# A change to a kernel

A Trainium2 kernel in raw Bass. Each change is traced through the code before it is run; then its result is given, and at the end why.

## The inputs

From the reference program:

~~~python
D_MODEL = 1024
BATCH = 1
SEQ = 256
DEPTH = 2
CHUNK = 64
Q_BLOCK = 128
PLE_DIM = 256
MLA_HEADS = 4
MLA_NOPE = 64
MLA_ROPE = 32
MLA_V = 64
MLA_Q_RANK = 192
MLA_KV_RANK = 128
ROPE_THETA = 10000.0
DIFF_HEADS = 4
DIFF_QK = 64
DIFF_V = 2 * DIFF_QK
SB_HEADS = 4
SB_D = 64
REL_BUCKETS = 32
REL_MAX_DIST = 128
N_EXPERTS = 16
N_GROUPS = 4
EXPERTS_PER_GROUP = N_EXPERTS // N_GROUPS
TOP_K = 2
D_EXPERT = 512
MLA_IN = MLA_Q_RANK + MLA_KV_RANK + MLA_ROPE
DIFF_IN = 2 * DIFF_HEADS * 2 * DIFF_QK + DIFF_HEADS * DIFF_V
SB_IN = 3 * SB_HEADS * SB_D
D_IN = MLA_IN + DIFF_IN + SB_IN
D_MIX = MLA_HEADS * MLA_V + DIFF_HEADS * DIFF_V + SB_HEADS * SB_D
DEEPNORM_ALPHA = (2 * DEPTH) ** 0.25
DEEPNORM_BETA = (8 * DEPTH) ** -0.25
EPS = 1e-5
NEG_INF = -1e30
GLA_HEADS = 4
GLA_DK = 128
GLA_DV = 128
GLA_QK = GLA_HEADS * GLA_DK
GLA_V = GLA_HEADS * GLA_DV
GLA_GATE_RANK = 16
GLA_GATE_NORM = 16.0
GLA_CHUNK = 64
GMLP_GROUPS = 4
GMLP_GROUP_CH = 128
GMLP_CHUNK = 128
MOBA_HEADS = 4
def setup_inputs(seed=0):
    out = dict(first_inputs(seed))
    for name, value in second_inputs(seed + 1).items():
        if name != "x":
            out[name + "_2"] = value
    return out
def setup_inputs(seed=0):
    import zlib
    import numpy as np
    out = dict(_drawn_inputs(seed))
    spreads = {}
    factors = {'mla_q_norm': 8.0,
     'mla_kv_norm': 4.767,
     'w_gate_up_2': 2.763,
     'b_gate_2': 7.772,
     'gla_norm_w_2': 27.333,
     'gmlp_ln_g_2': 51.629,
     'gmlp_ln_b_2': 48.596,
     'gmlp_b_s_2': 2.992}
    for name, (base, spread) in spreads.items():
        noise = np.random.default_rng([zlib.crc32(name.encode()), seed]).standard_normal(out[name].shape)
        drawn = base * np.exp(spread * noise) if base else spread * noise
        out[name] = __import__('jax').numpy.asarray(drawn.astype(out[name].dtype))
    for name, factor in factors.items():
        out[name] = (out[name] * factor).astype(out[name].dtype)
    return out
~~~

## The kernel

This version passes the check below. Parts that the changes do not touch are left out, as marked.

~~~python
from contextlib import ExitStack
import numpy as np
import concourse.mybir as mybir
F32 = mybir.dt.float32
F32R = mybir.dt.float32r
I32 = mybir.dt.int32
ALU = mybir.AluOpType
ACT = mybir.ActivationFunctionType
AX = mybir.AxisListType
P = 128
SLOTS = P // 2
GROUP = 4
# ... lines 13 to 169 left out
class Signals:
# ... lines 171 to 184 left out
    def landing(self, name, *label):
        return self.mark(name, *label, by=16)
    def also(self, name, *label):
        self.value[name, label] = self.count[name]
    def at(self, name, *label):
        return self.sem(name), self.value[name, label] if self.counted else 1
    def now(self, name):
        return self.sem(name), self.count.get(name, 0)
class Banks:
# ... lines 194 to 196 left out
    def restart(self):
        self.turn, self.former = 0, [()] * 8
    def hold(self, pe, label, banks, by):
        for sig, old in sorted({f for b in banks for f in self.former[b]}):
# ... lines 201 to 205 left out
    def take(self, pe, label, by, n=1, among=8):
        b = self.turn % among
        if b + n > among:
            b = 0
        self.turn = b + n
        return self.hold(pe, label, list(range(b, b + n)), by)
    def pairs(self):
        b = (self.turn + self.turn % 2) % 8
        self.turn = b + 4
        return b, (b + 2) % 8
    def wait_free(self, pe, bank):
        for sig, label in sorted({f for f in self.former[bank] if f}):
# ... lines 218 to 229 left out
def build(nc, a, out):
    with ExitStack() as ctx:
        def sb(name, shape, dt=F32):
# ... lines 233 to 236 left out
        sig = Signals(lambda name: ctx.enter_context(nc.semaphore(name)))
        banks = Banks(sig)
# ... lines 239 to 274 left out
        before = const[:, C_SBKEEP:C_SBKEEP + P]
# ... lines 276 to 374 left out
        def load_unit(sp, u):
# ... lines 376 to 387 left out
            sp.dma_start(u.whole, plan[u.u][1]).then_inc(*sig.landing(f"raw{u.raw}_loaded", u.u))
        def load_half(sp, u, half):
            ks = slice(4 * half, 4 * half + 4)
            sp.dma_start(u.whole[:, ks, :], plan[u.u][1][:, ks, :]).then_inc(*sig.landing(f"unit{u.u}_half{half}_loaded", u.u))
# ... lines 392 to 460 left out
        def project_T(pe, names, x, by, KC=KD, among=8, between=None, norm=None):
# ... lines 462 to 492 left out
        def project_T_wide(pe, names, x, by, KC=KD, among=8):
# ... lines 494 to 504 left out
        def project_rows(pe, label, names, n, x, by, among=8, at=None, between=None, norm=None, halfway=None):
# ... lines 506 to 510 left out
            for name in names:
# ... lines 512 to 514 left out
                if norm:
                    keep_clock(pe, banks.turn % among, 4)
# ... lines 517 to 562 left out
        def project_tiles(pe, names, x, by, among=8, norm=None):
            for name in names:
# ... lines 565 to 568 left out
                if norm:
                    keep_clock(pe, banks.turn % among, 4)
# ... lines 571 to 593 left out
        def rows_to_T(pe, label, first=0):
            for t in range(NT):
                keep_clock(pe, banks.turn % 4, 8 if t else first)
                turn_tile(pe, label, t)
        def turn_probs(pe, label, source, pairs, ok):
            pe.wait_ge(*ok)
            for i, b in enumerate(pairs):
                banks.hold(pe, f"{label} turn{i}", (b, b + 1), "dve_took" if i else "act_took")
# ... lines 602 to 604 left out
                last.then_inc(*sig.mark("ps", f"{label} turn{i}"))
# ... lines 606 to 613 left out
        def scores(pe, label, t, kq, at=None):
# ... lines 615 to 627 left out
        def rows_takes(e, feed, label, names, who, put, between=None):
# ... lines 629 to 764 left out
            dve.tensor_scalar(st[:, 0:4], st[:, 0:4], scale, None, ALU.mult).then_inc(*sig.mark(chain, f"{label} max"))
        def softmax_scalar(act, label, t, scale, st, dst, chain):
            view = score_view(banks.of(label), t)
            act.wait_ge(*sig.at(chain, f"{label} max"))
            for hd in range(4):
                last = act.activation(dst[:, hd, :], view[:, hd, :], ACT.Exp, bias=st[:, hd:hd + 1], scale=scale,
                                      accum_out=st[:, 4 + hd:5 + hd])
            last.then_inc(*sig.mark("act_took", label))
        def softmax_scale(dve, label, st, dst, n, chain):
            dve.wait_ge(*sig.at("act_took", label))
            dve.reciprocal(st[:, 8:12], st[:, 4:8]).then_inc(*sig.mark(chain))
            dve.wait_ge(*sig.now(chain))
            dve.tensor_tensor(dst, dst, bcast_last(st[:, 8:12], n), ALU.mult).then_inc(*sig.mark(chain, f"{label} probs"))
        def turn_takes(e, label, b, i, dst, put):
            e.wait_ge(*sig.at("ps", f"{label} turn{i}"))
            return put(dst[:, 2 * i:2 * i + 2, :], PS[:, b:b + 2, 0:384])
        def step(e, chain, ins, *label):
            ins.then_inc(*sig.mark(chain, *label))
            e.wait_ge(*sig.now(chain))
        pos_i = mem(3072, 2 * S).bitcast(I32).rearrange("p (a s) -> p a s", a=2)
        posk = mem(3072 + S, S)
        lam_in = mem(3584, 512).rearrange("p (j l n) -> p j l n", l=DEPTH, j=4)
        rw = mem(13312, KD * 16).rearrange("p (k e) -> p k e", k=KD)
        x_raw = mem(11264, KD * S).rearrange("p (k s) -> p k s", k=KD)
        posf = mem(4608, 512).rearrange("p (a s) -> p a s", a=2)
        ang, turns, red = mem(2048, 256), mem(2304, 256), (mem(2560, 256), mem(2816, 256))
        posq = small[:, 184:248].rearrange("p (t q) -> p t q", t=NT)
        past = tuple(v[:, c:c + 768].rearrange("p (q k) -> p q k", q=2) for v, c in (
            (opb_whole[0], 0), (opb_whole[1], 0), (opa_whole[0], 0), (opa_whole[0], 1024), (opa_whole[1], 0), (opa_whole[1], 1024),
            (arena, 11264), (arena, 12032)))
        bias_by_head = nc.dram_tensor("bias_by_head", (P, 4, 768), F32, kind="Internal").ap()
        def bias_landing(g):
            return (bias8.rearrange("p h k -> p (h k)") if g < 2 else mem(9216, 1536))[:, 768 * (g % 2):768 * (g % 2) + 768]
        TWO_PI = 6.283185307179586
        PI1 = 6.28125
        PI2 = float(np.float32(TWO_PI - PI1) - np.float32(np.float32(TWO_PI - PI1) % np.float32(2.0 ** -20)))
        PI3 = TWO_PI - PI1 - PI2
        MAGIC = 12582912.0
        def positions_sync(sp):
            for i, name in enumerate(("positions", "positions_2")):
                sp.dma_start(pos_i[:, i, :], a[name].rearrange("a s -> (a s)").partition_broadcast(P)).then_inc(
                    *sig.landing("positions_in", "all"))
        def tables_sync(sp):
            sp.dma_start(relb[:, :, :], a["bias_rows"]).then_inc(*sig.landing("tables_in"))
            sp.dma_start(const[:, C_COL:N_CONST], a["consts"][:, C_COL:N_CONST]).then_inc(*sig.landing("tables_in", "all"))
        def consts_sync(sp):
            sp.dma_start(const[:, 0:C_COL], a["consts"][:, 0:C_COL]).then_inc(*sig.landing("consts_in", "all"))
        def lambda_sync(sp):
            for j, n in enumerate(("q1", "k1", "q2", "k2")):
                sp.dma_start(lam_in[:, j, :, :].rearrange("p l n -> p (l n)"),
                             a["diff_lambda_" + n].rearrange("l n -> (l n)").partition_broadcast(P)).then_inc(
                    *sig.landing("small_in", "lambda"))
        def small_sync(sp):
            for dst, src in ((b1cols[:, :, 0], a["mla_q_norm"][:, 0:P]), (b1cols[0:64, :, 1], a["mla_q_norm"][:, P:Q_RANK]),
                             (b1cols[:, :, 2], a["mla_kv_norm"]), (b1cols[:, :, 3], a["diff_subln"]),
                             (b2cols[:, :, 4], a["gla_norm_w_2"])):
                sp.dma_start(dst, src.rearrange("l p -> p l")).then_inc(*sig.landing("small_in"))
            for l in range(DEPTH):
                sp.dma_start(b2cols[:, l, 0:4], a["b_gate_2"][l].rearrange("(c p) -> p c", p=P)).then_inc(
                    *sig.landing("small_in"))
            sp.dma_start(rb_row[:, :], a["router_b"].partition_broadcast(P)).then_inc(*sig.landing("small_in"))
            sp.dma_start(rw[:, :, :], a["router_w"].rearrange("(k p) e -> p k e", p=P)).then_inc(*sig.landing("small_in"))
            sp.dma_start(h[:, :, :], a["x"][0].rearrange("(t p) d -> p t d", p=P)).then_inc(*sig.landing("small_in", "all"))
        def tables_scalar(act):
            for g in range(4):
                name = f"bias {g}"
                act.wait_ge(*sig.at("ps", name))
                step(act, "act_took", act.activation(bias_landing(g).rearrange("p (q k) -> p q k", q=2),
                                                     PS[:, banks.of(name):banks.of(name) + 2, 0:384], ACT.Copy), name)
                act.dma_start(bias_by_head[:, g, :], bias_landing(g)).then_inc(*sig.landing("bias_out", "all"))
                yield
            act.wait_ge(*sig.at("bias_out", "all"))
            for j in range(4):
                act.dma_start(bias8[32 * j:32 * j + 32, :, :], bias_by_head[32 * j:32 * j + 16, :, :].rearrange(
                    "(h c) g (q k) -> (c g q) h k", h=4, q=2)).then_inc(*sig.landing("bias_in", "all"))
            yield
            sines(act, 0, red, "tab_dve")
            yield
            for l in range(DEPTH):
                act.wait_ge(*sig.at("tab_dve", f"lambda sums {l}"))
                act.activation(lam[:, l, 0:2], lam[:, l, 0:2], ACT.Exp).then_inc(*sig.mark("tab_act", f"lambda {l}"))
        def reduced_angles(dve, blk, ang, turns, red):
            c = "tab_dve"
            for part in range(2):
                r = red[part]
                step(dve, c, dve.tensor_scalar(turns, ang, 1.0 / TWO_PI, 0.25 * (1 - part), ALU.mult, ALU.add))
                step(dve, c, dve.tensor_scalar(turns, turns, MAGIC, None, ALU.add))
                step(dve, c, dve.tensor_scalar(turns, turns, MAGIC, None, ALU.subtract))
                yield
                step(dve, c, dve.scalar_tensor_tensor(r, turns, -PI1, ang, ALU.mult, ALU.add))
                step(dve, c, dve.scalar_tensor_tensor(r, turns, -PI2, r, ALU.mult, ALU.add))
                step(dve, c, dve.scalar_tensor_tensor(r, turns, -PI3, r, ALU.mult, ALU.add))
                yield
                if part == 0:
                    step(dve, c, dve.tensor_scalar(r, r, TWO_PI / 4, None, ALU.add))
                dve.tensor_scalar(r, r, 3.1415925, -3.1415925, ALU.min, ALU.max).then_inc(
                    *sig.mark(c, f"angle {blk}{part}"))
                yield
        def sines(act, blk, red, by):
            for part in range(2):
                act.wait_ge(*sig.at(by, f"angle {blk}{part}"))
                act.activation(rope_tab[:, 2 * blk + part, :], red[part], ACT.Sin,
                               scale=col(COL_SIGN) if part else 1.0).then_inc(*sig.mark("tab_act", f"rope {blk}"))
        def tables_vector(dve):
            c = "tab_dve"
            dve.wait_ge(*sig.at("positions_in", "all"))
            step(dve, c, dve.tensor_copy(posf, pos_i[:, :, :]))
            dve.tensor_copy(posk, posf[:, 0, :]).then_inc(*sig.mark(c, "positions"))
            yield
            dve.wait_ge(*sig.at("tables_in", "all"))
            step(dve, c, dve.tensor_tensor(relb[:, 0, :], relb[:, 0, :], relb[:, 1, :], ALU.subtract))
            dve.tensor_scalar(relb[:, 0, :], relb[:, 0, :], 8.0, None, ALU.mult).then_inc(*sig.mark(c, "bias steps"))
            yield
            dve.wait_ge(*sig.at("tab_pool", "positions"))
            for i in range(16):
                if i >= N_PAST and i % 4 == 0:
                    dve.wait_ge(*sig.at("ps", f"bias {(i - N_PAST) // 4}"))
                for t, k0, n in ((0, 0, P), (1, P, S)):
                    dve.scalar_tensor_tensor(past[i % N_PAST][:, :, k0:k0 + n], bcast_mid(posk[:, 0:n], 2), col(COL_STEP),
                                             bcast_last(posq[:, t, 2 * i:2 * i + 2], n), ALU.subtract, ALU.is_ge).then_inc(
                        *sig.mark(c, f"past {i}"))
                yield
            dve.wait_ge(*sig.at("small_in", "lambda"))
            for l in range(DEPTH):
                products = lam_in[:, 0::2, l, :]
                step(dve, c, dve.tensor_tensor(products, products, lam_in[:, 1::2, l, :], ALU.mult))
                dve.tensor_reduce(lam[:, l, 0:2], products, AX.X, ALU.add).then_inc(*sig.mark(c, f"lambda sums {l}"))
            yield
            step(dve, c, dve.tensor_scalar(ang, posf[:, 0, :], col(COL_INV1), None, ALU.mult))
            step(dve, c, dve.tensor_scalar(rope_tab[:, 3, :], posf[:, 1, :], col(COL_INV1 + 1), None, ALU.mult))
            halves = reduced_angles(dve, 0, ang, turns, red)
            take_steps(halves, 3)
            yield
            take_steps(halves, 5)
            yield
            dve.wait_ge(*sig.at("bias_in", "all"))
            for k0 in (64, 320):
                dve.tensor_tensor(bias8[0:64, :, k0:k0 + 64], bias8[0:64, :, k0:k0 + 64], bcast_mid(chunk_mask, 4),
                                  ALU.add).then_inc(*sig.mark(c, "bias"))
            yield
            for l in range(DEPTH):
                dve.wait_ge(*sig.at("tab_act", f"lambda {l}"))
                step(dve, c, dve.tensor_tensor(lam[:, l, 2:3], lam[:, l, 0:1], lam[:, l, 1:2], ALU.subtract))
                lam_init = 0.8 - 0.6 * float(np.exp(-0.3 * l))
                dve.tensor_scalar(lam[:, l, 3:4], lam[:, l, 2:3], lam_init, None, ALU.add).then_inc(*sig.mark(c, "lambdas"))
        def tables_gpsimd(pool):
            pool.wait_ge(*sig.at("tab_dve", "positions"))
            pool.wait_ge(*sig.now("mla_pool"))
            for c in range(4):
                for t in range(NT):
                    rows = slice(32 * c, 32 * c + 32)
                    of_block = posk[rows, P * t:P * t + P].rearrange("p (j x) -> p j x", j=4)[:, :, 8 * c:8 * c + 8]
                    step(pool, "tab_pool", pool.tensor_copy(
                        posq[rows, t, :].rearrange("p (g j q) -> p g j q", g=4, j=4),
                        of_block.rearrange("p j (g q) -> p g j q", q=2)), "positions")
# ... lines 920 to 925 stand in the diff
                    for j in range(4):
                        last = pe.matmul(PS[32 * j:32 * j + 32, b + q, 0:384], relb.rearrange("p a n -> p (a n)"),
                                         past[(4 * g + j) % N_PAST][:, q, :], start=True, stop=True)
                last.then_inc(*sig.mark("ps", f"bias {g}"))
                yield
        T0, T2, T1, T3 = (mem(1536 * i, 1536).rearrange("p (h n) -> p h n", h=4) for i in range(4))
        dqT = mem(6144, 1024).rearrange("p (c s) -> p c s", c=4)
        dkT = mem(7168, 1024).rearrange("p (c s) -> p c s", c=4)
        dv = mem(8192, 1024).rearrange("p (t h d) -> p t h d", t=NT, h=4)
        sqkT = mem(9216, 1024).rearrange("p (c s) -> p c s", c=4)
        sv = mem(10240, 512).rearrange("p (t h d) -> p t h d", t=NT, h=4)
        T0f = T0.rearrange("p h n -> p (h n)")
        crow = T0f[:, 0:640].rearrange("p (t n) -> p t n", t=NT)
        cqT = T0f[:, 640:1152].rearrange("p (c s) -> p c s", c=2)
        ckvT = T0f[:, 1152:1408]
        qf = mem(10752, 1024).rearrange("p (h s) -> p h s", h=4)
        kf = mem(11776, 1024).rearrange("p (h s) -> p h s", h=4)
        mv = mem(12800, 512).rearrange("p (t h d) -> p t h d", t=NT, h=4)
        su_q = pslot[:, 0:1024].rearrange("p (k h n) -> p k h n", k=2, h=4)
        su_kv = pslot[:, 1024:1536].rearrange("p (h n) -> p h n", h=4)
        su_kn = pslot[:, 1536:1792].rearrange("p (h n) -> p h n", h=4)
        su_vn = pslot[:, 1792:2048].rearrange("p (h n) -> p h n", h=4)
        kraw, kr, kr2 = mem(12800, S)[0:32, :], mem(12800, S)[64:96, :], mem(13056, S)[64:96, :]
        latent_T = mem(13056, S)[0:64, :]
        qr, qr2 = dqT[64:96, :, :], dkT[64:96, :, :]
        z, sp_, ex = T0, T1, T2
        M1, MT = T3, T2
        A1, A2, AT = T1, T2, T3
        orow1 = mem(6144, 1024).rearrange("p (t h d) -> p t h d", t=NT, h=4)
        y_raw = [mem(7168 + 512 * t, 512).rearrange("p (h s) -> p h s", h=4) for t in range(NT)]
        keep = bcast_mid(const[:, C_SBKEEP:C_SBKEEP + P], 4)
        sneg = bcast_mid(const[:, C_SBNEG:C_SBNEG + P], 4)
        ms = small[:, 16:32]
        st_mla = [small[:, 112 + 12 * t:124 + 12 * t] for t in range(NT)]
        st_diff = [[small[:, 32 + 24 * m + 12 * t:44 + 24 * m + 12 * t] for t in range(NT)] for m in range(2)]
        so1 = small[:, 80:112]
        def sb_q(hd):
            return sqkT[64 * (hd % 2):64 * (hd % 2) + 64, hd // 2, :]
        def sb_k(hd):
            return sqkT[64 * (hd % 2):64 * (hd % 2) + 64, 2 + hd // 2, :]
        def half_rows(b, hd):
            return PS[64 * (hd % 2):64 * (hd % 2) + 64, b, (hd // 2) * S:(hd // 2 + 1) * S]
        def tensor_block1(pe, tables, l):
            L = lambda *names: tuple(f"{n} {l}" for n in names)
            n_ = lambda name: f"{name} {l}"
            if l == 0:
                pe.wait_ge(*sig.at("warm", "tile"))
                for _ in range(30):
                    pe.matmul(PS[:, 7, 0:P], bias8[:, 0, 0:P], bias8[:, 0, P:2 * P], start=True, stop=True)
                project_first_unit(pe, units[0])
            else:
                project_rows(pe, n_("mla 0"), L("mla 0"), 256, hT, "act_took", among=4, norm=f"ln2 {l - 1}")
                project_T(pe, L("diff q0"), hT, "act_took")
            project_T(pe, L("diff q1"), hT, "act_took")
            for name in ("diff k0", "diff k1"):
                project_T(pe, L(name), hT, "act_took")
                take_steps(tables, 1)
            if l == 0:
# ... lines 984 to 989 stand in the diff
                                     k == KD - 1, k == 0)
            last.then_inc(*sig.mark("ps", n_("mla 1")))
            sig.also("ps", n_("mla 1 r"))
            take_steps(tables, 1)
            if l == 0:
                pe.wait_ge(*sig.at("consts_in", "all"))
            pe.wait_ge(*sig.at("act_took", n_("mla 1 r")))
            b = banks.take(pe, n_("mla 1 c"), "act_took")
            for t in range(NT):
                last = transpose(pe, PS[:, b, t * 64:t * 64 + 64], latent_T[:, t * P:(t + 1) * P])
            last.then_inc(*sig.mark("ps", n_("mla 1 c")))
            banks.turn = 1
            project_T(pe, L("sb q"), hT, "act_took")
            for taken in ("diff q0", "diff q1", "diff k0", "diff k1"):
                pe.wait_ge(*sig.at("act_took", n_(taken)))
            for t in range(NT):
                n = seg(t)[1]
                both = [banks.hold(pe, n_(f"diff s{t}{m}"), ((2 + m,), (4 + 2 * m, 5 + 2 * m))[t], "act_took") for m in range(2)]
                for hd in range(4):
                    for m, b in enumerate(both):
                        r = slice(64 * m, 64 * m + 64)
                        last = pe.matmul(score_view(b, t)[:, hd, :], dqT[r, hd, t * P:(t + 1) * P], dkT[r, hd, 0:n], start=True,
                                         stop=True)
                        if hd == 3:
                            last.then_inc(*sig.mark("ps", n_(f"diff s{t}{m}")))
            banks.turn = 0
            project_T(pe, L("sb k"), hT, "act_took")
            for t in range(NT):
                pe.wait_ge(*sig.at("mla_dve", n_(f"rows {t}")))
                b = banks.take(pe, n_(f"crow T{t}"), "act_took")
                transpose(pe, PS[:, b, 0:P], crow[:, t, 0:P])
                transpose(pe, PS[0:64, b, P:2 * P], crow[:, t, P:Q_RANK])
                transpose(pe, PS[:, b, 2 * P:3 * P], crow[:, t, Q_RANK:]).then_inc(*sig.mark("ps", n_(f"crow T{t}")))
            project_rows(pe, n_("sb v"), L("sb v"), 256, hT, "act_took", at=(3, 0))
            pe.wait_ge(*sig.at("mla_pool", n_("up weights")))
            pe.wait_ge(*sig.at("act_took", n_("crow T1")))
            b = banks.hold(pe, n_("mla v"), (1,), "act_took")
            for t in range(NT):
                last = pe.matmul(PS[:, b, t * S:(t + 1) * S], ckvT[:, t * P:(t + 1) * P],
                                 su_vn.rearrange("p h n -> p (h n)"), start=True, stop=True)
            last.then_inc(*sig.mark("ps", n_("mla v")))
            b = banks.hold(pe, n_("mla k"), (2,), "act_took")
            for c in range(2):
                last = pe.matmul(PS[:, b, c * S:(c + 1) * S], su_kn[:, 2 * c:2 * c + 2, :].rearrange("p h n -> p (h n)"),
                                 ckvT, start=True, stop=True)
            last.then_inc(*sig.mark("ps", n_("mla k")))
            b = banks.hold(pe, n_("mla qv"), (4, 5), "act_took dve_took")
            for hd in range(4):
# ... lines 1038 to 1041 left out
            turn_probs(pe, n_("diff"), A1, (6, 2), sig.at("diff_dve", n_("probs 1")))
# ... lines 1043 to 1072 left out
            pe.wait_ge(*sig.at("mla_dve", n_("q rope")))
# ... lines 1074 to 1081 left out
            pe.wait_ge(*sig.at("diff_dve", n_("rows")))
# ... lines 1083 to 1089 left out
            pe.wait_ge(*sig.at("diff_dve", n_("y lo 0")))
            accumulate_rows(pe, L("w_o 1"), opa, 2, n_("ln1"), False, False,
                            midway=lambda: pe.wait_ge(*sig.at("diff_dve", n_("y lo 1"))))
            turn_probs(pe, n_("mla"), M1, (0, 2), sig.at("mla_dve", n_("mla s1") + " probs"))
# ... lines 1094 to 1105 left out
            banks.turn = 1
# ... lines 1107 to 1116 left out
        def scalar_block1(act, feed, tables, l):
# ... lines 1118 to 1132 left out
            project_takes(act, feed, L("diff q1"), "act_took", into(dqT[:, 2:4, :]))
# ... lines 1134 to 1161 left out
            if l == 0:
                act.wait_ge(*sig.at("small_in", "all"))
                act.wait_ge(*sig.at("consts_in", "all"))
# ... lines 1165 to 1167 left out
            def diff_exp(t, m):
                k0, n = seg(t)
                softmax_scalar(act, n_(f"diff s{t}{m}"), t, 0.125, st_diff[m][t], (A1, A2)[m][:, :, k0:k0 + n], "diff_dve")
# ... lines 1171 to 1218 left out
            def mla_exp(t):
                k0, n = seg(t)
                softmax_scalar(act, n_(f"mla s{t}"), t, float((64 + 32) ** -0.5), st_mla[t], M1[:, :, k0:k0 + n], "mla_dve")
# ... lines 1222 to 1245 left out
                    act.wait_ge(*sig.at("ps", name))
                    copy(ple[:, t, 512 * half:512 * half + 512], PS[:, banks.of(name), :]).then_inc(*sig.mark("act_took", name))
                if half == 0:
                    turned_hi(act, n_("ln1"), 0)
                    norm_squares(act, n_("ln1"), 1)
            turned_hi(act, n_("ln1"), 1)
            feed(n_("ple proj"))
        def vector_block1(dve, feed, tables, l):
            L = lambda *names: tuple(f"{n} {l}" for n in names)
            n_ = lambda name: f"{name} {l}"
            copy = dve.tensor_copy
            if l > 0:
                feed(n_("mla 0"))
            if l == 0:
                feed.split_until(2)
                take_steps(tables, 2)
            feed(n_("diff q0"))
            take_steps(tables, 4)
            feed(n_("diff q1"))
            take_steps(tables, 4)
            feed(n_("diff k0"))
            take_steps(tables, 4)
            feed(n_("diff k1"))
            take_steps(tables, 4)
            if l == 0:
                feed(n_("mla 0"))
            take_steps(tables, 1)
            feed(n_("mla 1"))
            take_steps(tables, 2)
            c = "mla_dve"
            def k_rope():
                dve.wait_ge(*sig.at("act_took", n_("mla 1 r")))
                if l == 0:
                    dve.wait_ge(*sig.at("tab_act", "rope 0"))
                dve.tensor_tensor(kr, kraw, cos1[0:32, :], ALU.mult).then_inc(*sig.mark(c))
                step(dve, c, dve.stream_shuffle(kr2, kraw, SWAP_HALVES))
                step(dve, c, dve.tensor_tensor(kr2, kr2, sin1[64:96, :], ALU.mult))
                dve.tensor_tensor(kf[64:96, :, :], bcast_mid(kr, 4), bcast_mid(kr2, 4), ALU.add).then_inc(
                    *sig.mark(c, n_("k rope")))
            if l > 0:
                k_rope()
            dve.wait_ge(*sig.at("junk_act", n_("mla squares")))
            ms4 = ms[:, 0:4].rearrange("p (t j) -> p t j", j=2)
            dve.tensor_scalar(ms4[:, :, 0], ms4[:, :, 0], 1.0 / Q_RANK, None, ALU.mult).then_inc(*sig.mark(c))
            step(dve, c, dve.tensor_scalar(ms4[:, :, 1], ms4[:, :, 1], 1.0 / KV_RANK, None, ALU.mult))
            dve.tensor_scalar(ms[:, 4:8], ms[:, 0:4], 1.0, EPS_LN, ALU.mult, ALU.add).then_inc(*sig.mark(c, n_("mla var")))
            dve.wait_ge(*sig.at("mla_pool", n_("rstd")))
            for t in range(NT):
# ... lines 1294 to 1301 stand in the diff
            c = "diff_dve"
            def diff_max(t, m):
                k0, n = seg(t)
                softmax_vector(dve, n_(f"diff s{t}{m}"), t, 0.125, st_diff[m][t],
                               lambda v: dve.tensor_tensor(v, v, bias8[:, :, k0:k0 + n], ALU.add), c)
            def diff_probs(t):
                k0, n = seg(t)
                s1, s2 = A1[:, :, k0:k0 + n], A2[:, :, k0:k0 + n]
                for m in range(2):
                    dve.wait_ge(*sig.at("act_took", n_(f"diff s{t}{m}")))
                    step(dve, c, dve.reciprocal(st_diff[m][t][:, 8:12], st_diff[m][t][:, 4:8]))
                f2 = st_diff[1][t][:, 8:12]
                step(dve, c, dve.scalar_tensor_tensor(f2, f2, lam[:, l, 3:4], st_diff[0][t][:, 4:8], ALU.mult, ALU.mult))
                step(dve, c, dve.tensor_tensor(s2, s2, bcast_last(f2, n), ALU.mult))
# ... lines 1316 to 1326 stand in the diff
            if l == 0:
                dve.wait_ge(*sig.at("rw_act", 0))
                lo_part(dve, rw_s[1][:, :, :], rw[:, :, :], rw_s[0][:, :, :]).then_inc(*sig.mark("rw_dve", 0))
            take_steps(tables, 1)
            if l == 0:
                dve.wait_ge(*sig.at("tab_dve", "lambdas"))
            diff_probs(0)
# ... lines 1334 to 1339 stand in the diff
            dve.tensor_tensor(qr, qv[64:96, :, :], bcast_mid(cos1[64:96, :], 4), ALU.mult).then_inc(*sig.mark(c))
            step(dve, "dve_took", dve.tensor_tensor(qr2, qv[96:128, :, :], bcast_mid(sin1[96:128, :], 4), ALU.mult), n_("mla qv"))
            dve.wait_ge(*sig.now(c))
            dve.tensor_tensor(qf[64:96, :, :], qr, qr2, ALU.add).then_inc(*sig.mark(c, n_("q rope")))
            turn_takes(dve, n_("diff"), 2, 1, AT, copy).then_inc(*sig.mark("dve_took", n_("diff") + " turn1"))
            c = "sb_dve"
            dve.wait_ge(*sig.at("act_took", n_("sb z1")))
            dve.scalar_tensor_tensor(ex, z, -1.0, z, ALU.mult, ALU.max).then_inc(*sig.mark(c, n_("minus size")))
            feed(n_("diff v0"))
            dve.wait_ge(*sig.at("sb_act", n_("log")))
            step(dve, c, dve.scalar_tensor_tensor(sp_, z, 0.0, ex, ALU.max, ALU.add))
            for q0 in (0, S):
                dve.tensor_tensor(sp_[:, :, q0:q0 + P], sp_[:, :, q0:q0 + P], keep, ALU.mult).then_inc(
                    *sig.mark(c, n_("softplus")))
            for q0 in (0, S):
                dve.tensor_tensor(z[:, :, q0:q0 + P], z[:, :, q0:q0 + P], sneg, ALU.add).then_inc(
                    *sig.mark(c, n_("logits masked")))
            feed(n_("diff v1"))
            c = "diff_dve"
            def mla_max(t):
                k0, n = seg(t)
                softmax_vector(dve, n_(f"mla s{t}"), t, float((64 + 32) ** -0.5), st_mla[t], lambda v: dve.tensor_tensor(
                    v[0:64, :, n - 64:n], v[0:64, :, n - 64:n], bcast_mid(chunk_mask, 4), ALU.add), "mla_dve")
            def mla_probs(t):
                k0, n = seg(t)
                softmax_scale(dve, n_(f"mla s{t}"), st_mla[t], M1[:, :, k0:k0 + n], n, "mla_dve")
            dve.wait_ge(*sig.at("sb_dve", n_("logits masked")))
            for i in range(2):
                dve.wait_ge(*sig.at("ps", n_(f"sb later {i}")))
                zi = z[:, 2 * i:2 * i + 2, :]
                dve.tensor_tensor(zi, zi, PS[:, 4 + 2 * i:6 + 2 * i, 0:384], ALU.subtract).then_inc(
                    *sig.mark("dve_took", n_("sb later")))
            dve.wait_ge(*sig.at("junk_act", n_("diff squares")))
            dve.tensor_scalar(so1[:, 8:16], so1[:, 0:8], 1.0 / P, EPS_LN, ALU.mult, ALU.add).then_inc(*sig.mark(c, n_("diff var")))
            dve.wait_ge(*sig.at("diff_pool", n_("rstd")))
            lam_init = 0.8 - 0.6 * float(np.exp(-0.3 * l))
            over_sum = small[:, 32:56].rearrange("p (t n) -> p t n", t=NT)[:, :, 8:12]
            rstd8 = so1[:, 16:24].rearrange("p (t h) -> p t h", t=NT)
            step(dve, c, dve.scalar_tensor_tensor(rstd8, rstd8, 1.0 - lam_init, over_sum, ALU.mult, ALU.mult))
            o8 = orow1.rearrange("p t h d -> p (t h) d")
            dve.tensor_tensor(o8, o8, bcast_last(so1[:, 16:24], P), ALU.mult).then_inc(*sig.mark(c, n_("rows")))
            dve.wait_ge(*sig.at("act_took", n_("sb y")))
            lo_part(dve, opa[1][:, 6:8, :], one_bank(banks.of(n_("sb y")), 2), opa[0][:, 6:8, :]).then_inc(
                *sig.mark("dve_took", n_("sb y")))
            mla_max(0)
            for t in range(NT):
                s = slice(t * P, (t + 1) * P)
                dve.wait_ge(*sig.at("diff_act", n_(f"y hi {t}")))
# ... lines 1388 to 1401 left out
            if l == 0:
                dve.wait_ge(*sig.at("small_in", "all"))
            norm_vector(dve, n_("ln1"), ALPHA)
            feed(n_("ple proj"))
        def gpsimd_block1(pool, l):
# ... lines 1407 to 1416 left out
            pool.wait_ge(*sig.at("mla_dve", n_("mla var")))
            rstd(pool, ms[:, 8:12], ms[:, 4:8]).then_inc(*sig.mark("mla_pool", n_("rstd")))
            pool.wait_ge(*sig.at("diff_dve", n_("diff var")))
# ... lines 1420 to 1442 left out
        def tensor_experts(pe, l):
# ... lines 1444 to 1526 left out
            def turn_hidden(e_):
                b = banks.take(pe, n_(f"turn {e_}"), "dve_took", among=4)
# ... lines 1529 to 1531 left out
                last.then_inc(*sig.mark("ps", n_(f"turn {e_}")))
# ... lines 1533 to 1574 left out
            banks.turn = 0
# ... lines 1576 to 1602 left out
        def scalar_experts(act, feed, l):
# ... lines 1604 to 1636 left out
            def turn_hidden(e_):
                name = n_(f"turn {e_}")
                act.wait_ge(*sig.at("ps", name))
                if e_ > 0:
                    act.wait_ge(*sig.at("dve_took", n_(f"turn {e_ - 1}")))
# ... lines 1642 to 1724 left out
        def vector_experts(dve, feed, l):
# ... lines 1726 to 1770 left out
            def turn_hidden(e_):
                name = n_(f"turn {e_}")
# ... lines 1773 to 1811 left out
        def tensor_again(pe, l):
# ... lines 1813 to 1822 left out
            for e_ in range(N_EXP):
# ... lines 1824 to 1835 left out
                last.then_inc(*sig.mark(c, f"turn {e_}"))
                pe.wait_ge(*sig.at(v, f"turn {e_}"))
# ... lines 1838 to 1851 left out
        def vector_again(dve, l):
# ... lines 1853 to 1859 left out
            for e_ in range(N_EXP):
# ... lines 1861 to 1864 left out
                dve.wait_ge(*sig.at(e, f"turn {e_}"))
                dve.tensor_copy(again_hT.rearrange("p t k s -> p t (k s)"), PS[:, 0:2, :]).then_inc(*sig.mark(c, f"turn {e_}"))
# ... lines 1867 to 1869 left out
        def sync_again(sp, l):
            for e_ in range(N_EXP):
                sp.wait_ge(*(sig.at(f"again{l}_pe", f"down {e_ - 1}") if e_ else sig.at(f"again{l}_dve", "ready")))
                for j, n in enumerate(("gate", "up")):
                    sp.dma_start(again_w[j].rearrange("p (k n) -> p k n", k=KD),
                                 a["w_" + n][l, e_].rearrange("(p k) n -> p k n", p=P)).then_inc(
                        *sig.landing(f"again{l}_up_in", e_))
                sp.wait_ge(*sig.at(f"again{l}_pe", f"up {e_}"))
                sp.dma_start(again_w[0].rearrange("p (k n) -> p k n", k=4),
                             a["w_down"][l, e_].rearrange("(k p) n -> p k n", p=P)).then_inc(
                    *sig.landing(f"again{l}_down_in", e_))
# ... lines 1881 to 1910 left out
        def tensor_block2(pe, l):
# ... lines 1912 to 1915 left out
            project_T(pe, L("gla q0", "gla q1"), hT, "act_took")
# ... lines 1917 to 1974 left out
            project_T(pe, L("mix q0", "mix q1"), hT, "act_took")
# ... lines 1976 to 2016 left out
            banks.turn = 0
# ... lines 2018 to 2034 left out
        def scalar_block2(act, feed, l):
# ... lines 2036 to 2049 left out
            for i, name in enumerate(L("gla q0", "gla q1")):
# ... lines 2051 to 2095 left out
            for i, name in enumerate(L("mix q0", "mix q1")):
# ... lines 2097 to 2165 left out
        def vector_block2(dve, feed, l):
# ... lines 2167 to 2172 left out
            feed(*L("gla q1", "gla k0"))
# ... lines 2174 to 2235 left out
            feed(n_("mix q1"))
# ... lines 2237 to 2321 left out
            feed(*L("w_out 0", "w_out 1", "w_out 2"))
            norm_vector(dve, n_("ln1b"), ALPHA)
            feed(n_("w_out 3"))
            for i in range(N_STAGE + 1):
                if i < N_STAGE:
                    feed(n_(f"ff1 {i}"))
                    dve.wait_ge(*sig.at("act_took", n_(f"ff1 {i}" if i else "ff1 0 turned")))
                    dve.tensor_tensor(relu2[i % 2], relu_t[i % 2], relu_t[i % 2], ALU.mult).then_inc(
                        *sig.mark("ff_dve", n_(f"square {i}")))
                    q = 2 * (i % 4)
                    dve.wait_ge(*sig.at("ff_act", n_(f"up {i}")))
                    lo_part(dve, opa[1][:, q:q + 2, :], relu2[i % 2], opa[0][:, q:q + 2, :]).then_inc(
                        *sig.mark("ff_dve", n_(f"up {i}")))
                if 0 < i < N_STAGE:
                    feed(n_(f"ff2 {i - 1}"))
            norm_vector(dve, n_("ln2b"), ALPHA, turned=l + 1 < DEPTH)
            feed(n_(f"ff2 {N_STAGE - 1}"))
        def gpsimd_block2(pool, l):
            L = lambda *names: tuple(f"{n} {l}" for n in names)
            n_ = lambda name: f"{name} {l}"
            pool.wait_ge(*sig.at("act_took", n_("gla at")))
            for r0 in (0, 64):
                half = at_[r0:r0 + 64, :, :]
                pool.affine_select(out=half, in_=half, compare_op=ALU.is_ge, fill=0.0, base=0, pattern=[[0, 8], [1, 64]],
                                   channel_multiplier=-1).then_inc(*sig.mark("gla_pool", n_("lower half")))
                pool.wait_ge(*sig.now("gla_pool"))
            pool.wait_ge(*sig.at("gla_dve", n_("var")))
            rstd(pool, so2[:, 16:24], so2[:, 8:16]).then_inc(*sig.mark("gla_pool", n_("rstd")))
            pool.wait_ge(*sig.at("params_in", n_("gmlp")))
            pool.affine_select(out=sg_ws, in_=sg_ws, compare_op=ALU.is_ge, fill=0.0, base=0, pattern=[[0, 4], [1, P]],
                               channel_multiplier=-1).then_inc(*sig.mark("gmlp_pool", n_("causal")))
            for t in range(NT):
                pool.wait_ge(*sig.at("gmlp_dve", n_(f"var {t}")))
                rstd(pool, sz[t][:, 4:5], sz[t][:, 3:4]).then_inc(*sig.mark("gmlp_pool", n_(f"rstd {t}")))
            norm_gpsimd(pool, n_("ln1b"))
            norm_gpsimd(pool, n_("ln2b"))
        def x_in(sp, half):
            sp.dma_start(x_raw[:, 4 * half:4 * half + 4, :], a["xT"][512 * half:512 * half + 512, :].rearrange(
                "(k p) s -> p k s", p=P)).then_inc(*sig.landing(f"x_half{half}_in", "all"))
        def param(sp, label, *pairs):
            for dst, src in pairs:
                sp.dma_start(dst, src).then_inc(*sig.landing("params_in", label))
        def up_params(sp, l):
            wq = a["mla_w_uq"][l].rearrange("r (h n) -> r h n", h=4)
            if l:
                sp.wait_ge(*sig.at("norm_dve", f"ln2 {l - 1} new1"))
            param(sp, f"up {l}", (su_q[:, 0, :, 0:96], wq[0:P, :, :]), (su_q[0:64, 1, :, 0:96], wq[P:Q_RANK, :, :]),
                  (pslot[:, 1024:1536], a["mla_w_ukv"][l]))
# ... lines 2370 to 2376 stand in the diff
                    small_sync(sp)
            if name == "w_o 0":
                sp.wait_ge(*sig.at("ps", f"mla qv {l}"))
                sp.wait_ge(*sig.at("mla_pool", f"up weights {l}"))
                norm_params(sp, f"ln1 {l}", a["ln1_g"][l], a["ln1_b"][l])
                sp.wait_ge(*sig.at("ps", f"mla s1 {l}"))
                sp.dma_start(pT, a["pT"][l].rearrange("(k p) s -> p k s", p=P)).then_inc(*sig.landing("p_in", l))
            if (name, l) in (("diff q0", 1), ("gla v1", 0)):
                layer = 0 if name == "diff q0" else 1
                late = max((u for u in units if u.raw == AT_PARAMS and u.name[-1] == str(layer)), key=lambda u: u.u)
                sp.wait_ge(*sig.at("ps", late.name))
                norm_params(sp, f"ln2 {layer}", a["ln2_g"][layer], a["ln2_b"][layer])
            if name == "gla q1":
                sp.wait_ge(*sig.at("norm_dve", "ln2 1 new1" if l == 0 else "ln2b 0 new1"))
                param(sp, f"lr {l}", (lr_up[0:16, :], a["w_gate_up_2"][l]), (lr_up[16:32, :], a["w_gate_up_2"][l]),
                      (lr_raw, a["w_in_2"][l][:, GLR:GLR + 16].rearrange("(k p) n -> p k n", p=P)))
            if name == "gmlp v0":
                sp.wait_ge(*sig.at("ps", f"gate pre {l}"))
                sp.wait_ge(*sig.at("lr_dve", l))
                param(sp, f"gmlp {l}", (sg_g, a["gmlp_ln_g_2"][l].partition_broadcast(P)),
                      (sg_b, a["gmlp_ln_b_2"][l].partition_broadcast(P)),
                      (sg_ws, a["gmlp_w_sT"][l].rearrange("g s t -> s g t")),
                      (pslot[:, 1536:2048], a["gmlp_b_s_2"][l].rearrange("g t -> (g t)").partition_broadcast(P)))
            if name == "w_out 0":
                sp.wait_ge(*sig.at("dve_took", f"gmlp vs {l}"))
                norm_params(sp, f"ln1b {l}", a["ln1_g_2"][l], a["ln1_b_2"][l])
            if name == "ff1 4":
                sp.wait_ge(*sig.at("norm_dve", f"ln1b {l} new1"))
                norm_params(sp, f"ln2b {l}", a["ln2_g_2"][l], a["ln2_b_2"][l])
        def sync_program(sp):
            first, ends = N_HALVED, [place["diff q1 1"], place["gla q1 0"]]
            for half in range(2):
                x_in(sp, half)
                load_half(sp, units[0], half)
            for half in range(2):
                load_half(sp, units[1], half)
            positions_sync(sp)
            tables_sync(sp)
            for half in range(2):
                load_half(sp, units[2], half)
            consts_sync(sp)
            for l, end in enumerate(ends):
                for u in units[first:end]:
                    before_unit(sp, u.name[:-2], int(u.name[-1]))
                    load_unit(sp, u)
                first = end
                sp.wait_ge(*sig.at("route_dve", f"flag {l}"))
                yield
# ... lines 2425 to 2429 left out
            for t in range(NT):
                for c in (0, 512):
                    sp.wait_ge(*sig.at("norm_dve", f"ln2b {DEPTH - 1} new{t}{c // 512}"))
                    sp.dma_start(out[0, t * P:(t + 1) * P, c:c + 512], h[:, t, c:c + 512]).then_inc(
                        *sig.landing("out_stored", "all"))
            sp.wait_ge(*sig.at("out_stored", "all"))
# ... lines 2436 to 2447 left out
        def scalar_program(act):
            feed, tables = Feed(act, split_scalar), tables_scalar(act)
            for i in range(2):
                act.wait_ge(*sig.at(f"x_half{i}_in", "all"))
# ... lines 2452 to 2514 left out
        sig.restart(counted=True)
# ... lines 2516 to 2540 left out
~~~

## The check

Each version is built for the chip and then run in the instruction-level simulator with its race detector on. The run must end, and the outputs must be finite and agree with the reference within bounds. A version can fail by a data race, a semaphore race, a deadlock, NaN or inf, wrong values, a read of memory that it has not written, or a refusal by the build. The simulator fills memory that was never written with NaN and refuses most reads of bytes that still belong to an earlier tile.

## Change 1, to the kernel above

~~~diff
--- before.py
+++ after.py
@@ -920,6 +920,8 @@
         def tables_tensor(pe):
             pe.wait_ge(*sig.at("tab_dve", "bias steps"))
             for g in range(4):
+                if g == 3:
+                    banks.turn = 6
                 b = banks.take(pe, f"bias {g}", "act_took", n=2)
                 pe.wait_ge(*sig.at("tab_dve", f"past {4 * g + 3}"))
                 for q in range(2):
@@ -984,6 +986,8 @@
                 project_rows(pe, n_("mla 0"), L("mla 0"), 256, hT, "act_took")
                 take_steps(tables, 1)
             u = use(pe, n_("mla 1"))
+            if l == 0:
+                banks.turn = 0
             b = banks.take(pe, n_("mla 1 r"), "act_took")
             for k in range(KD):
                 last = weights_still(pe, PS[0:96, b, 0:S], u, at_k(u.pair, k, 0, 96), at_k(hT, k, 0, S), k == 0,
@@ -1294,8 +1298,7 @@
                 dve.tensor_scalar(crow[:, t, 0:Q_RANK], crow[:, t, 0:Q_RANK], ms[:, 8 + 2 * t:9 + 2 * t], None, ALU.mult)
                 dve.tensor_scalar(crow[:, t, Q_RANK:], crow[:, t, Q_RANK:], ms[:, 9 + 2 * t:10 + 2 * t], None,
                                   ALU.mult).then_inc(*sig.mark(c, n_(f"rows {t}")))
-            if l > 0:
-                feed(n_("sb q"))
+            feed(n_("sb q"))
             take_steps(tables, 1)
             if l == 0:
                 dve.wait_ge(*sig.at("tab_dve", "bias"))
@@ -1316,11 +1319,6 @@
                 dve.tensor_tensor(s1, s1, s2, ALU.subtract).then_inc(*sig.mark(c, n_(f"probs {t}")))
             diff_max(0, 0)
             diff_max(0, 1)
-            if l == 0:
-                c = "mla_dve"
-                k_rope()
-                c = "diff_dve"
-                feed(n_("sb q"))
             diff_max(1, 0)
             diff_max(1, 1)
             feed(n_("sb k"))
@@ -1334,6 +1332,8 @@
             feed(n_("sb v"))
             diff_probs(1)
             c = "mla_dve"
+            if l == 0:
+                k_rope()
             dve.wait_ge(*sig.at("ps", n_("mla qv")))
             qv = two_banks(banks.of(n_("mla qv")))
             dve.wait_ge(*sig.at(c, n_("k rope")))
@@ -2370,7 +2370,7 @@
         def norm_params(sp, label, g, b):
             param(sp, label, (pslot[:, 0:D], g.partition_broadcast(P)), (pslot[:, D:2 * D], b.partition_broadcast(P)))
         def before_unit(sp, name, l):
-            if name == ("diff q1" if l else "sb q"):
+            if name == ("diff q1" if l else "sb v"):
                 up_params(sp, l)
                 if l == 0:
                     lambda_sync(sp)
~~~

### Trace

1. The diff, in order.
   - `tables_tensor`: at g == 3, `banks.turn = 6` before the two-bank take.
   - `tensor_block1`, l == 0: `banks.turn = 0` before the take for `mla 1 r`.
   - `vector_block1`: `feed(sb q)` comes before the bias step in both layers.
   - The l == 0 block with `k_rope()` and the later `feed(sb q)` is removed.
   - `k_rope()` at l == 0 now follows `diff_probs(1)`. It touches `kraw`, `kr`, `kr2`, `kf` and `mla_dve`.
   - `before_unit`: the layer 0 parameter, lambda and small loads go before `sb v` instead of `sb q`.

2. Banks. `take` with turn 6, n=2 gives 6+2 = 8, not above 8, so bias 3 gets (6, 7) and turn becomes 8. `mla 1 r` gets bank 0 and turn becomes 1. After bias 3, `mla 1 c` computes 8 % 8 = 0 and gets bank 0. Then `banks.turn = 1` puts `sb q` in 1. The t=0 scores hold 2 and 3, and the t=1 scores hold (4,5) and (6,7). `banks.turn = 0` puts `sb k` in 0.

3. Can a reused bank still be unread? Each grant goes through `hold`, which loops over `self.former[b]`; its wait lines are left out. For `mla 1 c` the predecessor is `mla 1 r`, and `pe.wait_ge(*sig.at("act_took", n_("mla 1 r")))` is printed before the take. Bias 3 is evacuated through `banks.of(name)`, so the reader follows the new number. For `mla 1 r` the predecessor in bank 0 is `bias 1`, read by ScalarE, which does not need `mla 1 r` for that read. No cycle or stale reader appears.

4. DVE table steps at l == 0: 2+4+4+4+4 = 18 covers positions, bias steps and 16 past tiles. Step 19, after `feed(mla 0)`, waits for `small_in` lambda. Those DMAs are now behind the loads of `sb q` and `sb k`. Does `sb k` need a raw slot that DVE frees only after step 19? In feed order the units are diff q0, q1, k0, k1, mla 0, mla 1, sb q, sb k: indices 0 to 7. `sync_program` issues units 0, 1 and 2 by `load_half`, which has no wait, so at least three raw buffers are indicated. With three, unit 7 needs unit 4, `mla 0`, already fed. Two would need unit 5, not yet fed, but three unguarded loads speak against two. The release lines are left out.

5. Parameters. `up_params` at l == 0 writes `pslot` with no predecessor wait, and is now later. GpSimd's up weights and the `mla 0/1` statistics can follow once unit 7 is issued; nothing printed makes that issue need `rstd`. `lam_in` is arena 3584..4095, inside A1 (3072..4607). DVE reads it in step 19, before `diff_max`, and ScalarE's A1 exponentials wait on those maxima. Closed.

6. Earlier `feed(sb q)`: could it overwrite a past tile? The past tiles lie in `opa_whole`, `opb_whole` and arena 11264..12799. Weight units are addressed through `u.pair`, and `opa` holds activation operands such as `opa[0][:, 6:8, :]`. The weight buffer's declaration is left out; layer 1 already uses this feed position. `feed(sb q)` needs a load and a free pair, neither tied to the bias table in the printed lines.

7. Later `k_rope`. It waits for `mla 1 r` and `rope 0`. Its ordinals on `mla_dve` come after `rows` and before `q rope`, as formerly. DVE then waits for `k rope`, and PE waits for `q rope` on the same counter, so the `kf` part that `k_rope` writes is covered.

8. Overlap: `kraw` and `kr` use 12800..13055, `kr2` 13056..13311, and `mv` is 12800..13311. PE can finish `mla v` before `k_rope` now. Does ScalarE's `mv` write wait for `k rope`? That write is in the left-out range. Formerly the t=1 maxima also followed `k_rope`, so an ordering could have been implied by them. An explicit wait would not deadlock: `diff_probs(1)` needs the score exponentials, produced earlier in ScalarE order. This place stays open.

9. `kf` rows 64:96 overlap the past tiles in arena 11264..12799. DVE waits `bias_in`, hence bias 3, before `k_rope`; closed.

10. Forecast: the banks and counters hold together, and the load order is consistent with three raw slots. The riskiest new access is the late `kraw` read against `mv`; no printed line closes it directly. The `k rope` label suggests an explicit guard, so a pass is likelier, with a data race as the main alternative.

Verdict before the run: it passes the check (chance of passing: 66 in 100).

### Result

The version failed with a semaphore race.

~~~text
SemaphoreRace: DVE (I-868) waits for semaphore $118 small_in >= 64, which can be met by SP (I-82) (incremented it to 16), SP (I-83) (incremented it to 32), SP (I-84) (incremented it to 48), SP (I-85) (incremented it to 64) and also by SP (I-92) (incremented it to 176), SP (I-93) (incremented it to 192), SP (I-94) (incremented it to 208), SP (I-95) (incremented it to 224): on hardware the wait may pass after either.
~~~

## Trying a fix

DVE's wait in `tables_vector` for `small_in` `lambda` counts the four DMAs of `lambda_sync`, I-82 to I-85, 4 * 16 = 64. `small_sync` follows at once and raises the same semaphore by ten more landings, 80 to 224; I-92 to I-95 are its last four. SP waits for nothing between them, so four later landings can stand in for the lambda loads. The changed line is `"sb v"` in `before_unit`: it moves both groups behind two more units. A repair can keep the uncounted landings off this wait. A semaphore of its own for lambda does so without stalling SP or moving the loads. The other printed `small_in` waits take `all`, and `tables_in` is likewise waited for in full.

~~~diff
--- before.py
+++ after.py
@@ -814,5 +814,5 @@
                 sp.dma_start(lam_in[:, j, :, :].rearrange("p l n -> p (l n)"),
                              a["diff_lambda_" + n].rearrange("l n -> (l n)").partition_broadcast(P)).then_inc(
-                    *sig.landing("small_in", "lambda"))
+                    *sig.landing("lambda_in", "all"))
         def small_sync(sp):
             for dst, src in ((b1cols[:, :, 0], a["mla_q_norm"][:, 0:P]), (b1cols[0:64, :, 1], a["mla_q_norm"][:, P:Q_RANK]),
@@ -885,5 +885,5 @@
                         *sig.mark(c, f"past {i}"))
                 yield
-            dve.wait_ge(*sig.at("small_in", "lambda"))
+            dve.wait_ge(*sig.at("lambda_in", "all"))
             for l in range(DEPTH):
                 products = lam_in[:, 0::2, l, :]
~~~

`lambda_in` receives only the four lambda landings, so 64 is its total and nothing else can meet the wait. `small_in` then ends at 160, and its `all` waits follow by label. One semaphore more is used, and a left-out reader of the old label would fail the build. The larger risk is a fault hidden so far: ScalarE's `mv` write against the later `k_rope` read of `kraw`, whose guard is not printed. Chance of passing: 66 in 100.

The patched version failed with a data race.

~~~text
RaceCondition: Single-core race (core 0)
READ(arena) without proper synchronization with prior op WRITE(arena) which is Activation instruction #82, but this READ is only synchronized with Activation instructions through #79.
Prior Instruction I-467 : ACT Activation wait:S[ps]>=23 out=[dt.float32@arena_set+12800:[[13568, 128], [1, 512]]] in=[dt.float32@PS_set+512:[[4096, 128], [1, 512]], 0, 1, 0] func=ActivationFunctionType.Copy  update:S[act_took]++1
Current Instruction I-995 : DVE TensorTensor wait:S[tab_act]>=2 out=[dt.float32@arena_set+881152:[[13568, 32], [1, 256]]] in=[dt.float32@arena_set+12800:[[13568, 32], [1, 256]], dt.float32@rope_tab_set:[[1024, 32], [1, 256]]] op=AluOpType.mult  update:S[mla_dve]++1
~~~

### A second try, on top of the first

The semaphore race is gone; a fault that it hid now shows, the one left open in step 8 of the trace. I-467, ScalarE instruction #82, copies PSUM bank 1, `mla v`, into `mv` at arena 12800 to 13311 after `ps` 23 alone. I-995, the first multiply of `k_rope`, reads `kraw` at 12800, while DVE is ordered only behind ScalarE's #79. Moving `k_rope()` below `diff_probs(1)` set this off, as nothing makes `mv` wait for it. The repair must order the copy after `k rope`, which also covers `kr` and `kr2`. The copy's lines are left out, but it waits for PE's mark, so a PE wait before `mla v` supplies the order and keeps the late `k_rope`.

~~~diff
--- before.py
+++ after.py
@@ -1028,4 +1028,5 @@
             pe.wait_ge(*sig.at("mla_pool", n_("up weights")))
             pe.wait_ge(*sig.at("act_took", n_("crow T1")))
+            pe.wait_ge(*sig.at("mla_dve", n_("k rope")))
             b = banks.hold(pe, n_("mla v"), (1,), "act_took")
             for t in range(NT):
~~~

`k rope` is marked by the last DVE read of `kraw`, `kr` and `kr2`, so the chain through PE to the `mv` copy closes the overlap. The new risk is a cycle: before `k_rope` DVE needs the t=1 scores and `sb k`, both issued by PE before the new wait, and ScalarE work up to #79, which precedes #82. A further hidden fault elsewhere is possible. Chance of passing: 77 in 100.

The patched version passed the check.

The run confirms that both reported races are gone; the patched version was not run on a chip. The patch cures both faults and keeps the late `k_rope`, with more order than needed: in layer 0 PE's `mla v`, `mla k`, `mla qv`, the two `diff` turns and `sb z0` now also wait for `k rope`, though of this work only the copy into `mv` lacked an order that it needs. What PE issues after the `q rope` wait was behind `k rope` already. A wait at that left-out copy would be narrower. The mark `k rope` sits on the add, which reads `kr` and `kr2`; the last read of `kraw` is the `stream_shuffle` before it, for which DVE waits, so the mark covers that read too. No run tested the second patch alone.

## Why change 1 failed

Two rules decide the case. The first comes from the first message, and the DMA skill page states its hardware ground: a wait must not be reachable through increments that it did not count, unless they are ordered after the wait or after the counted ones, or the waiter already knows that the counted ones have landed. `lambda_sync`, `small_sync` and the wait read alike in the passing kernel, but there SP issues both groups ahead of the load of `sb q`. Likely DVE was there already ordered, ahead of step 19, behind that load, which SP issued after them; the lines of `feed` are left out.

The second rule: a write over bytes that another engine reads needs an order after that read. Before the change `k_rope()` stood ahead of the t=1 maxima, for which ScalarE's t=1 exponentials wait. Likely its `mv` copy follows them in its queue, which ordered it after the reads.

A chip could be harmed by the first fault: the Trainium skill's DMA page says completions of DMAs in flight on one semaphore can fill a count before an earlier one has landed. DVE could then multiply stale `lam_in`.

The trace in hindsight. Step 4 reached the deciding wait and said "Step 19, after `feed(mla 0)`, waits for `small_in` lambda", but tested only for a raw-slot deadlock. It did not count the semaphore. Counting 64 against 224 would have shown that an intermediate value was awaited with ten more DMAs possibly in flight.

Step 5 checked the address range of `lam_in` and its later overwrite, but not whether the wait proves that its bytes landed. Step 10's "the banks and counters hold together" was therefore false, since no step counted `small_in`.

Step 8 named the second fault exactly: the overlap of `kraw` with `mv`, and the order that the t=1 maxima may have implied. Step 10 then took the `k rope` label as a sign of an explicit guard, and the second run showed that there was none. An order that a move takes away has to be found again in a printed line before a pass is forecast.

Step 3 named ScalarE as reader of bank 0 without quoting a line.

To carry over. When a change moves DMA loads nearer to their reader, recount every wait on their semaphore: a wait for an intermediate value is unsafe if increments that it does not count are ordered neither after the wait nor after the increments that it counts, unless the waiter already knows that the counted ones have landed. When it moves a read later, look for the line that still holds back the next write of those bytes.
